# A change to a kernel

A Trainium2 kernel in Tile. Each change is traced through the code before it is run; then its result is given, and at the end why.

## The inputs

From the reference program:

~~~python
D_MODEL = 1024
BATCH = 1
SEQ = 256
DEPTH = 2
N_MIXERS = 2
HEAD_DIM = 64
MEM_LEN = 256
MEM_HEADS = 4
MEM_WIDTH = MEM_HEADS * HEAD_DIM
MIX_WIDTH = D_MODEL - MEM_WIDTH
CONV_WIDTH = 31
MOBA_HEADS = MIX_WIDTH // HEAD_DIM
MOBA_BLOCK = 256
MOBA_TOPK = 3
Q_CHUNK = 64
N_GROUPS = 4
EXPERTS_PER_GROUP = 8
EXPERT_TOPK = 2
D_EXPERT = 512
LN_EPS = 1e-5
DEEPNORM_ALPHA = (2 * DEPTH) ** 0.25
DEEPNORM_BETA = (8 * DEPTH) ** -0.25
N_CONV_LAYERS = (DEPTH + 1) // 2
N_MOBA_LAYERS = DEPTH // 2
ROPE_THETA = 10000.0
NORM_EPS = 1e-6
Q_BLOCK = 128
BIG = 1e9
NSA_HEADS = 8
NSA_KV_GROUPS = 2
NSA_HEADS_PER_GROUP = NSA_HEADS // NSA_KV_GROUPS
CMP_BLOCK = 32
CMP_STRIDE = 16
CMP_HIDDEN = 256
SLC_BLOCK = 64
SLC_TOPK = 16
WINDOW = 512
NSA_WIDTH = NSA_HEADS * HEAD_DIM
NSA_KV_WIDTH = NSA_KV_GROUPS * HEAD_DIM
DIFF_HEADS = 4
DIFF_QK_WIDTH = DIFF_HEADS * 2 * HEAD_DIM
DIFF_V_DIM = 2 * HEAD_DIM
DIFF_WIDTH = DIFF_HEADS * DIFF_V_DIM
SGU_CHUNK = 128
SGU_GROUPS = 4
SGU_WIDTH = 512
def setup_inputs(seed=0):
    out = dict(first_inputs(seed))
    for name, value in second_inputs(seed + 1).items():
        if name != "x":
            out[name + "_2"] = value
    return out
def setup_inputs(seed=0):
    import zlib
    import numpy as np
    out = dict(_drawn_inputs(seed))
    spreads = {}
    factors = {'conv_ln_g': 5.135,
     'conv_ln_b': 3.993,
     'b_rg': 7.473,
     'b_re': 5.455,
     'cmp_pos_k_2': 34.195,
     'cmp_pos_v_2': 3.013,
     'diff_lk1_2': 5.392,
     'diff_lk2_2': 22.432,
     'sgu_norm_2': 7.36,
     'b_merge_2': 8.0,
     'diff_subln_2': 2.715}
    for name, (base, spread) in spreads.items():
        noise = np.random.default_rng([zlib.crc32(name.encode()), seed]).standard_normal(out[name].shape)
        drawn = base * np.exp(spread * noise) if base else spread * noise
        out[name] = __import__('jax').numpy.asarray(drawn.astype(out[name].dtype))
    for name, factor in factors.items():
        out[name] = (out[name] * factor).astype(out[name].dtype)
    return out
~~~

## The kernel

This version passes the check below. Parts that the changes do not touch are left out, as marked.

~~~python
import math
from contextlib import ExitStack
import numpy as np
import concourse.bass as bass
import concourse.tile as tile
from concourse import mybir
from concourse._compat import with_exitstack
F32 = mybir.dt.float32
F32R = mybir.dt.float32r
I32 = mybir.dt.int32
AF = mybir.ActivationFunctionType
OP = mybir.AluOpType
AX = mybir.AxisListType
P = 128
T = 256
D = 1024
KD = D // P
DEPTH = 2
ALPHA = (2 * DEPTH) ** 0.25
LN_EPS = 1e-5
NORM_EPS = 1e-6
SCALE = 64 ** -0.5
NEG = -1e30
NG, NE, FE = 4, 8, 512
CAP = 64
D_FF = 2816
N_CMP = 15
C_ID, C_UP, C_IOTA, C_RS, C_FREQ, C_N1 = 0, 128, 256, 384, 420, 421
C_TRI, C_ROT, C_M01, C_MNEG, C_HM, C_SEL, C_N = 421, 677, 805, 837, 869, 877, 907
def make_consts():
    c = np.zeros((P, C_N), np.float32)
    i = np.arange(P)
    c[:, C_ID:C_ID + P] = np.eye(P)
    for p in range(P):
        half = (p % 64) < 32
        c[p + 32 if half else p - 32, C_ROT + p] = -1.0 if half else 1.0
    c[:, C_UP:C_UP + P] = i[:, None] < i[None, :]
    c[:, C_TRI + P:C_TRI + 2 * P] = np.where(i[None, :] <= i[:, None], 0.0, NEG)
    c[:, C_IOTA:C_IOTA + P] = i[None, :]
    n = np.arange(16)
    for a in range(2):
        ok = (16 * n + 31)[None, :] <= (i + a * P)[:, None]
        ok[:, N_CMP:] = False
        c[:, C_M01 + 16 * a:C_M01 + 16 * a + 16] = ok
        c[:, C_MNEG + 16 * a:C_MNEG + 16 * a + 16] = np.where(ok, 0.0, NEG)
    c[:, C_HM:C_HM + 8] = (i // 16)[:, None] == np.arange(8)[None, :]
    c[:60, C_SEL:C_SEL + 30] = (np.arange(60) % 30)[:, None] == np.arange(30)[None, :]
    c[:72, C_RS:C_RS + 36] = (np.arange(72) % 36)[:, None] == np.arange(36)[None, :]
    freq = (10000.0 ** (-np.arange(32, dtype=np.float64) / 32)).astype(np.float32)
    c[:, C_FREQ] = freq[i % 32]
    return c
ROW = {"ln1_g": 0, "ln1_b": 8, "ln2_g": 16, "ln2_b": 24, "sgu_b": 32, "b_r": 36}
N_ROW = 38
V_DWB, V_LNG, V_LNB, V_BM, V_SUB, V_SN = 0, 6, 12, 18, 66, 68
N_V = 76
class Unit:
    def __init__(self, tiles, nk, n):
        self.tiles, self.nk, self.n, self.pieces, self.gate = tiles, nk, n, None, None
class Kern:
    def __init__(self, ctx, tc, a, out):
        self.ctx, self.tc, self.nc, self.a, self.out = ctx, tc, tc.nc, a, out
        self.dbg = {}
        ep = ctx.enter_context
        self.cp = ep(tc.tile_pool(name="cp", bufs=1))
        self.wp = ep(tc.tile_pool(name="wp", bufs=RAW_BUFS))
        self.hp = ep(tc.tile_pool(name="hp", bufs=HL_BUFS))
        self.pp = ep(tc.tile_pool(name="pp", bufs=4, space=bass.MemoryType.PSUM))
        self.n = 0
        self.cold = False
        self.nraw, self.rx = 0, None
        self.nhl, self.hx = 0, None
    def phase(self, es, name):
        self.sp = es.enter_context(self.tc.tile_pool(name="sp_" + name, bufs=2))
    def uid(self, s):
        self.n += 1
        return f"{s}_{self.n}"
    def ps(self, name="ps"):
        return self.pp.tile([P, 512], F32, tag="pd", name=self.uid(name))
    def pa(self, name="pa"):
        return self.pp.tile([P, 512], F32, tag="pa", name=self.uid(name))
    def small(self, shape, name="sm", dt=F32, tag=None, bufs=None):
        return self.sp.tile(shape, dt, tag=tag or name, name=self.uid(name), bufs=bufs)
    def dump(self, name, ap):
        if name in self.dbg:
            self.nc.sync.dma_start(self.dbg[name], ap)
    def raw(self):
        if self.cold:
            return self.rx.tile([P, RAW_SIZE], F32, tag="rawx", name=self.uid("raw"), bufs=RX_BUFS)
        self.nraw += 1
        if self.rx and self.nraw % (RAW_BUFS + RX_BUFS) >= RAW_BUFS:
            return self.rx.tile([P, RAW_SIZE], F32, tag="rawx", name=self.uid("raw"), bufs=RX_BUFS)
        return self.wp.tile([P, RAW_SIZE], F32, tag="raw", name=self.uid("raw"))
    def load_unit(self, srcs, nk, kd=None):
# ... lines 94 to 96 left out
        for k0 in range(0, nk, kt):
            k1 = min(nk, k0 + kt)
            t = self.raw()[:, :(k1 - k0) * n].rearrange("p (k n) -> p k n", n=n)
            step = kd or k1 - k0
# ... lines 101 to 108 left out
    def load_cols(self, w, cols, kd=None):
        wv = w.rearrange("(k p) n -> p k n", p=P)
        return self.load_unit([wv[:, :, c0:c1] for c0, c1 in cols], w.shape[0] // P, kd)
    def load_rows(self, w, nk, mapping="k p"):
        return self.load_unit([w.rearrange("(k p) n -> p k n" if mapping == "k p" else "(p k) n -> p k n", p=P)], nk)
    def split(self, unit, eng=None):
        if unit.pieces:
            return unit.pieces
        n = unit.n
        step = max(1, HL_SIZE // n)
        unit.pieces = res = []
        for b0, b1, t in unit.tiles:
            for k0 in range(b0, b1, step):
                k1 = min(b1, k0 + step)
                src = t[:, k0 - b0:k1 - b0, :]
                pool, bufs = self.hp, 1 if self.cold else None
                self.nhl += 1
                if self.hx and self.nhl % (HL_BUFS + HX_BUFS) >= HL_BUFS:
                    pool, bufs = self.hx, HX_BUFS
                hi = pool.tile([P, HL_SIZE], F32R, tag="hl", name=self.uid("whi"), bufs=bufs)
                hi = hi[:, :(k1 - k0) * n].rearrange("p (k n) -> p k n", n=n)
                lo = pool.tile([P, HL_SIZE], F32R, tag="lo", name=self.uid("wlo"), bufs=bufs)
                lo = lo[:, :(k1 - k0) * n].rearrange("p (k n) -> p k n", n=n)
                if unit.gate is None:
                    self.nc.scalar.activation(hi, src, AF.Copy)
                else:
                    self.nc.scalar.activation(hi, src, AF.Identity, scale=unit.gate)
# ... lines 136 to 138 left out
        return res
    def split_act(self, hi, lo, src, scale=None):
        if scale is None:
            self.nc.scalar.activation(hi, src, AF.Copy)
            self.nc.vector.tensor_tensor(lo, src, hi.bitcast(F32), op=OP.subtract)
        else:
            self.nc.scalar.activation(hi, src, AF.Identity, scale=scale)
            self.nc.vector.scalar_tensor_tensor(lo, src, scale, hi.bitcast(F32), OP.mult, OP.subtract)
    def mm(self, out, lhsT, rhs, start, stop):
        self.nc.tensor.matmul(out, lhsT, rhs, start=start, stop=stop)
    def fm(self, unit, xh, xl, banks, eng=None):
        nk, nc_ = unit.nk, unit.n // P
        for k0, k1, hi, lo in self.split(unit, eng):
            self.fm_part(k0, k1, hi, lo, nk, nc_, xh, xl, banks)
    def fm_part(self, k0, k1, hi, lo, nk, nc_, xh, xl, banks):
        for c in range(nc_):
            o = banks[c // 2][:, (c % 2) * T:(c % 2) * T + T]
            cs = slice(c * P, (c + 1) * P)
            for k in range(k0, k1):
                h, w = hi[:, k - k0, cs], lo[:, k - k0, cs]
                self.mm(o, h, xh[:, k, :], k == 0 and c % 2 == 0, False)
                self.mm(o, h, xl[:, k, :], False, False)
                self.mm(o, w, xh[:, k, :], False, k == nk - 1 and (c % 2 == 1 or c == nc_ - 1))
    def tmm(self, unit, xh, xl, outs, first=True, last=True, tt_outer=False, eng=None, last_first=False, tts=(0, 1)):
        pieces = list(self.split(unit, eng))
        if last_first:
            pieces = pieces[-1:] + pieces[:-1]
        k_first, k_last = pieces[0][0], pieces[-1][1] - 1
        def part(tt, k0, k1, hi, lo):
            ts = slice(tt * P, (tt + 1) * P)
            for k in range(k0, k1):
                st, en = first and k == k_first, last and k == k_last
                for o, cs in outs[tt]:
                    self.mm(o, xh[:, k, ts], hi[:, k - k0, cs], st, False)
                for o, cs in outs[tt]:
                    self.mm(o, xh[:, k, ts], lo[:, k - k0, cs], False, False)
                for o, cs in outs[tt]:
                    self.mm(o, xl[:, k, ts], hi[:, k - k0, cs], False, en)
# ... lines 177 to 184 left out
    def rsqrt_cols(self, out, a):
        V = self.nc.vector
        n = a.shape[1]
        h = self.small([P, n], f"rc_h{n}", bufs=3)
        t = self.small([P, n], f"rc_t{n}", bufs=3)
        V.tensor_scalar(out.bitcast(I32), a.bitcast(I32), -0.5, float(0x5F3759DF), OP.mult, OP.add)
        V.tensor_scalar(h, a, -0.5, None, OP.mult)
        for _ in range(3):
# ... lines 193 to 198 left out
    def rsqrt(self, v, n):
        nc = self.nc
        y = self.small([P, n], f"rs_y{n}", bufs=1 if n > 64 else 3)
        t = self.small([P, n], f"rs_t{n}", bufs=1 if n > 64 else 3)
        nc.vector.tensor_scalar(y.bitcast(I32), v.bitcast(I32), -0.5, float(0x5F3759DF), OP.mult, OP.add)
        for _ in range(3):
            nc.vector.scalar_tensor_tensor(t, v, -0.5, y, OP.mult, OP.mult)
            nc.vector.tensor_tensor(t, t, y, op=OP.mult)
            nc.vector.scalar_tensor_tensor(y, t, 1.5, y, OP.add, OP.mult)
        return y
    def row_bcast(self, out, r, stop=True):
        for c in range(0, out.shape[1], 256):
            o = out[:, c:min(c + 256, out.shape[1])]
            sel = self.ident[0:N_ROW, r:r + 1].to_broadcast([N_ROW, P])
            self.mm(o, sel, self.rows[:, 0:o.shape[1]], True, stop)
            r += 1
    def transpose(self, out, in_):
        k = in_.shape[0]
        self.nc.tensor.transpose(out, in_, self.ident[:k, :k])
    def setup(self):
        nc, a, cp = self.nc, self.a, self.cp
        self.c = cp.tile([P, C_N1], F32, name="consts")
        nc.scalar.dma_start(self.c[:, 0:P], a["consts"][:, 0:P])
        self.ident = self.c[:, C_ID:C_ID + P]
        self.ones = cp.tile([P, P], F32, name="ones")
        nc.gpsimd.memset(self.ones, 1.0)
        self.one = cp.tile([P, 1], F32, name="one")
        nc.gpsimd.memset(self.one, 1.0)
        self.mv2 = cp.tile([P, 2, 2], F32, name="mv2")
        self.rs2 = cp.tile([P, 2], F32, name="rs2")
    def load_vecs(self):
        nc, a, cp = self.nc, self.a, self.cp
        q = nc.gpsimd
        tmp = self.hp.tile([P, HL_SIZE], F32, tag="hl", name="vrows")
        self.vrows = v, dw, pv = tmp[:N_V, 768:896], tmp[:31, 0:768], tmp[:64, 896:1024]
        nc.scalar.dma_start(dw, a["conv_dw_w"][0])
        for r, n, src in ((V_DWB, 6, a["conv_dw_b"]), (V_LNG, 6, a["conv_ln_g"]), (V_LNB, 6, a["conv_ln_b"])):
            nc.scalar.dma_start(v[r:r + n, :], src.rearrange("o (r c) -> (o r) c", c=P))
        for r, n, src in ((V_BM, 48, a["b_merge_2"]),
                          (V_SUB, 2, a["diff_subln_2"]), (V_SN, 8, a["sgu_norm_2"])):
            q.dma_start(v[r:r + n, :], src.rearrange("o (r c) -> (o r) c", c=P))
        for i, nm in enumerate(("cmp_pos_k_2", "cmp_pos_v_2")):
            q.dma_start(pv[32 * i:32 * i + 32, :], a[nm].rearrange("l (c j) d -> (l c) (j d)", j=2))
        self.rows = cp.tile([N_ROW, 256], F32, name="rows")
        nc.gpsimd.memset(self.rows, 0.0)
        for nm in ("ln1_g", "ln1_b", "ln2_g", "ln2_b"):
            q.dma_start(self.rows[ROW[nm]:ROW[nm] + 8, :], a[nm].rearrange("l (c n) -> (l c) n", n=256))
# ... lines 246 to 250 left out
    def setup_conv_vecs(self):
        nc = self.nc
        v, dw, pv = self.vrows
        self.dw = self.hx.tile([P, 6, 31], F32, name="dw")
        self.cvec = self.hx.tile([P, 18], F32, name="cvec")
        t = self.ps("dps")
        for c in range(6):
            self.transpose(t[:, c * 32:c * 32 + 31], dw[:, c * P:(c + 1) * P])
        self.transpose(t[:, 192:210], v[:18, :])
        nc.vector.tensor_copy(self.dw, t[:, :192].rearrange("p (c j) -> p c j", j=32)[:, :, :31])
        nc.vector.tensor_copy(self.cvec, t[:, 192:210])
    def setup_vecs(self):
        nc, cp = self.nc, self.cp
        v, dw, pv = self.vrows
        self.vec = cp.tile([P, N_V], F32, name="vec")
        t = self.ps("vps")
        self.transpose(t[:, :N_V], v)
        self.transpose(t[:, 128:192], pv)
        nc.vector.tensor_copy(self.vec, t[:, :N_V])
        self.pos = cp.tile([P, 64], F32, name="cpos")
        nc.vector.tensor_copy(self.pos, t[:, 128:192])
    def transposed_split(self, x, pool, tag, bufs=None):
        xh = pool.tile([P, KD, T], F32R, tag=tag, bufs=bufs, name=self.uid("xTh"))
        xl = pool.tile([P, KD, T], F32R, tag=tag, bufs=bufs, name=self.uid("xTl"))
        for k2 in range(0, KD, 2):
            t = self.ps("xT")
            for k in (k2, k2 + 1):
                for tt in range(2):
                    o = (k - k2) * T + tt * P
                    src = x[tt] if isinstance(x, list) else x[:, tt]
                    self.transpose(t[:, o:o + P], src[:, k * P:(k + 1) * P])
            self.split_act(xh[:, k2:k2 + 2, :], xl[:, k2:k2 + 2, :], t.rearrange("p (k t) -> p k t", k=2))
        return xh, xl
    def ln_stats(self, x, mv, rstd):
        V = self.nc.vector
        for tt in range(2):
            st = self.small([P, 2, 6], "ln_st")
            for h in range(2):
                V.bn_stats(st[:, h, :], x[:, tt, h * 512:(h + 1) * 512])
            V.bn_aggr(mv[:, tt], st)
            var = self.small([P, 1], "ln_var")
            V.tensor_scalar(var, mv[:, tt, 1:2], LN_EPS, None, OP.add)
            self.rsqrt_cols(rstd[:, tt:tt + 1], var)
    def ln_rows(self, grow, brow):
        gb = [self.pa("lng"), self.pa("lng"), self.pa("lnb"), self.pa("lnb")]
        for h in range(2):
            self.row_bcast(gb[h], grow + 2 * h)
            self.row_bcast(gb[2 + h], brow + 2 * h)
        return gb
    def ln_apply(self, x, mv, rstd, gb, rows_first=False):
        V = self.nc.vector
        for t0, h0 in (((0, None), (1, None)) if rows_first else ((None, 0), (None, 1))):
            for i in range(2):
                tt, h = (t0, i) if h0 is None else (i, h0)
                s = slice(h * 512, (h + 1) * 512)
                V.scalar_tensor_tensor(x[:, tt, s], x[:, tt, s], mv[:, tt, 0:1], gb[h], OP.subtract, OP.mult)
            for i in range(2):
                tt, h = (t0, i) if h0 is None else (i, h0)
                s = slice(h * 512, (h + 1) * 512)
                V.scalar_tensor_tensor(x[:, tt, s], x[:, tt, s], rstd[:, tt:tt + 1], gb[2 + h], OP.mult, OP.add)
    def layernorm(self, x, grow, brow):
        gb = self.ln_rows(grow, brow)
        mv, rstd = self.small([P, 2, 2], "ln_mv"), self.small([P, 2], "ln_rstd")
        self.ln_stats(x, mv, rstd)
        self.ln_apply(x, mv, rstd, gb)
    def rms_rstd(self, x, tt, n):
        nc = self.nc
        ss = self.small([P, 2], "rms_ss", bufs=4)
        for h in range(2):
            m = n // 2
            junk = self.small([P, 512], "ropet", tag="t2", bufs=T2_BUFS)
            nc.scalar.activation(junk[:, :m], x[:, tt, h * m:(h + 1) * m], AF.Square, accum_out=ss[:, h:h + 1])
        v = self.small([P, 1], "rms_v", bufs=4)
        nc.vector.tensor_scalar(v, ss[:, 0:1], ss[:, 1:2], n * NORM_EPS, OP.add, OP.add)
        r = self.small([P, 1], "rms_r", bufs=4)
        self.rsqrt_cols(r, v)
        return r
    def softmax_rows(self, sc, mask, n):
        nc = self.nc
        e = self.small([P, T], "att_e", bufs=4)
# ... lines 331 to 341 left out
    def attention_pair(self, jobs, out, first, last, causal):
        nc = self.nc
        V = nc.vector
# ... lines 345 to 351 left out
        for j, sc in zip(jobs, scs):
# ... lines 353 to 365 left out
        for sc, es in zip(scs, ess):
# ... lines 367 to 385 left out
    def causal_mask(self, tt):
        return self.tri[:, P:2 * P] if tt == 0 else self.tri
    def memory_attention(self, qT, yh, yl):
        for c in range(2):
            jobs = []
            for hh in range(2):
                r = slice(hh * 64, hh * 64 + 64)
                h = 2 * c + hh
                jobs.append(dict(rows=r, q=qT[r, c, :], k=self.memK[r, c, :], gate=None,
                                 v=lambda kb, h=h: self.memV[:, kb, h * 64:(h + 1) * 64]))
            o = self.attention_pair(jobs, None, True, True, False)
            self.split_act(yh[:, 6 + c, :], yl[:, 6 + c, :], o[:, :T])
    def mem_kv(self, pool):
# ... lines 399 to 403 left out
        self.memK = self.fb.tile([P, 2, T], F32, name="memK")
        self.memV = self.fb.tile([P, 2, T], F32, name="memV")
        unit = self.load_cols(a["w_mem_kv"], [(0, 512)])
        tk = self.ps("mk")
        tv = self.ps("mv")
# ... lines 409 to 419 left out
    def out_proj(self, l, yh, yl, x):
        nc = self.nc
        for n2 in range(2):
            unit = self.load_cols(self.a["w_o"][l], [(n2 * 512, n2 * 512 + 512)])
            o = [self.ps("wo") for _ in range(2)]
            self.tmm(unit, yh, yl, [[(o[t], slice(0, 512))] for t in range(2)], tt_outer=n2 == 1, last_first=l == 0)
            for tt in range(2):
                s = x[:, tt, n2 * 512:(n2 + 1) * 512]
                nc.vector.scalar_tensor_tensor(s, s, ALPHA, o[tt], OP.mult, OP.add)
        self.layernorm(x, ROW["ln1_g"] + 4 * l, ROW["ln1_b"] + 4 * l)
    def mixer_conv(self, x):
        nc, a = self.nc, self.a
        with ExitStack() as es:
            self.phase(es, "conv")
            big = self.hx = es.enter_context(self.tc.tile_pool(name="mc", bufs=1))
            a8 = es.enter_context(self.tc.tile_pool(name="mc8", bufs=4))
            xh, xl = self.transposed_split(x, a8, "a8")
            hp = big.tile([P, 6, T + 30], F32, tag="hpad", name="hpad")
            nc.gpsimd.memset(hp[:, :, 0:30], 0.0)
            cv = big.tile([P, 6, T], F32, tag="cv", name="cv")
            w = a["conv_w_in"][0]
            qm = big.tile([P, 2, T], F32, tag="qm", name="qm0")
            ptmp = big.tile([P, T], F32, tag="ptmp", name="ptmp")
            self.setup_conv_vecs()
            onesc = big.tile([P, P], F32, name="onesc")
# ... lines 445 to 455 left out
            def pool_taps(out, c, j0):
                G = nc.gpsimd
                G.tensor_scalar(out, hp[:, c, j0:j0 + T], self.dw[:, c, j0:j0 + 1],
                                self.cvec[:, V_DWB + c:V_DWB + c + 1], OP.mult, OP.add)
                for j in range(j0 + 1, 31):
                    G.tensor_tensor(ptmp, hp[:, c, j:j + T], self.dw[:, c, j:j + 1].to_broadcast([P, T]), op=OP.mult)
                    G.tensor_tensor(out, out, ptmp, op=OP.add)
# ... lines 463 to 499 left out
            yh = a8.tile([P, KD, T], F32R, tag="a8", name="yh0")
            yl = a8.tile([P, KD, T], F32R, tag="a8", name="yl0")
# ... lines 502 to 506 left out
            sq = big.tile([P, 6, T], F32, tag="hpad", name="sq")
# ... lines 508 to 531 left out
    def expert_unit(self, l, e, which):
        g, j = divmod(e, NE)
        if which < 2:
            return self.load_rows(self.a["w_gate" if which == 0 else "w_up"][l, g, j], 8, "p k" if e or which else "k p")
        return self.load_rows(self.a["w_down"][l, g, j], 4, "p k")
    def route(self, l, x, r, m2):
        nc, a = self.nc, self.a
        V = nc.vector
        iota = self.c[:, C_IOTA:C_IOTA + P]
        ((_, _, wt),) = self.load_unit([a["w_rg"][l].rearrange("(k p) n -> p k n", p=P),
                                        a["w_re"][l].rearrange("(k p) n -> p k n", p=P)], KD).tiles
        wr = self.hp.tile([P, HL_SIZE], F32R, tag="hl", name=self.uid("wr"))[:, :KD * 72].rearrange("p (k n) -> p k n", k=KD)
# ... lines 544 to 549 left out
        lt = m2.tile([72, T], F32, name=self.uid("lgT"), tag="pgt")
# ... lines 551 to 556 left out
        L = lg[:, 0:72].rearrange("p (t n) -> p t n", t=2)
        gl, el = L[:, :, 0:4], L[:, :, 4:36]
        scratch = m2.tile([P, FE], F32, name=self.uid("scratch"), tag="up", bufs=1)
        used = [0]
        def st(shape, name):
            if name in ("key", "ccomb", "flag", "rg", "go") or len(shape) == 2:
                return r.tile(shape, F32, name=self.uid(name), tag=name)
            c0 = used[0]
            used[0] = c1 = c0 + math.prod(shape[1:])
            assert c1 <= FE
            t = scratch[:, c0:c1]
            if len(shape) == 3:
                return t.rearrange("p (a b) -> p a b", a=shape[1])
            return t.rearrange("p (a b c) -> p a b c", a=shape[1], b=shape[2]) if len(shape) == 4 else t
        def first_max(v, n, name):
            m = st([P, 2], name + "m")
            V.tensor_reduce(m, v, AX.X, OP.max)
            eq = st([P, 2, n], name + "e")
            mb = m.unsqueeze(2).to_broadcast([P, 2, n])
            V.tensor_tensor(eq, v, mb, op=OP.is_ge)
            V.tensor_tensor(eq, eq, ioff[:, :, :n], op=OP.mult)
            i = st([P, 2], name + "i")
            V.tensor_reduce(i, eq, AX.X, OP.min)
            oh = st([P, 2, n], name + "o")
            V.tensor_tensor(oh, ioff[:, :, :n], i.unsqueeze(2).to_broadcast([P, 2, n]), op=OP.is_equal)
            return m, oh
# ... lines 583 to 586 left out
        V.tensor_tensor(ge, gl, gm.unsqueeze(2).to_broadcast([P, 2, 4]), op=OP.subtract)
# ... lines 588 to 602 left out
        V.tensor_tensor(d, m2, m1, op=OP.subtract)
# ... lines 604 to 607 left out
        V.tensor_tensor(w1, w1, gw, op=OP.mult)
        w2 = st([P, 2], "w2")
        V.tensor_tensor(w2, w1, d, op=OP.mult)
        wi = st([P, 2, 8], "wi")
        wj = st([P, 2, 8], "wj")
        V.tensor_tensor(wi, o1, w1.unsqueeze(2).to_broadcast([P, 2, 8]), op=OP.mult)
        V.tensor_tensor(wj, o2, w2.unsqueeze(2).to_broadcast([P, 2, 8]), op=OP.mult)
        V.tensor_tensor(wi, wi, wj, op=OP.add)
        V.tensor_tensor(wj, o1, o2, op=OP.add)
# ... lines 617 to 642 left out
        val = r.tile([P, 2, 32, 4], F32R, name=self.uid("val"), tag="val")
# ... lines 644 to 657 left out
        ni = r.tile([P, 1], I32, name=self.uid("ni"), tag="ni")
        V.tensor_copy(ni, ncold)
        ccomb = st([P, 2, 32], "ccomb")
        V.tensor_tensor(ccomb, comb, cold, op=OP.mult)
        self.dump("key", key)
        return dict(key=key, rg=rg, oh=oh, val=val, ccomb=ccomb, flag=flag, ni=ni, xT=(xTh, xTl))
    def moe(self, l, x, following):
        nc, a = self.nc, self.a
        with ExitStack() as es:
            self.phase(es, f"moe{l}")
            mp = es.enter_context(self.tc.tile_pool(name=f"moe_{l}", bufs=1))
            xh = mp.tile([P, 2, KD, P], F32R, tag="xh", name=self.uid("xh"))
            xl = mp.tile([P, 2, KD, P], F32R, tag="xl", name=self.uid("xl"))
            with self.tc.tile_pool(name=f"moe2_{l}", bufs=2) as m2:
                R = self.route(l, x, mp, m2)
# ... lines 673 to 681 left out
            with self.tc.tile_pool(name=f"cold_{l}", bufs=2) as m2:
# ... lines 683 to 692 left out
    def hot_experts(self, l, x, xh, xl, R, m2):
        nc = self.nc
        V = nc.vector
        iota = self.c[:, C_IOTA:C_IOTA + P]
        NX = NG * NE
        st = [dict() for _ in range(NX)]
        grp = [dict() for _ in range(NG)]
        def gather(e0):
            g = e0 // NE
            pd = m2.tile([P, 2, 2, 2, CAP], F32R, tag="pd", name=self.uid("pd"), bufs=1)
# ... lines 703 to 706 left out
            xg = m2.tile([P, KD, 2, P], F32R, tag="xg", name=self.uid("xg"))
# ... lines 708 to 719 left out
            gs = m2.tile([P, 2, 4], F32, tag="gs", name=self.uid("gs"), bufs=3)
            V.tensor_copy(gs, gv[:, :8].rearrange("p (e n) -> p e n", n=4))
            cs = m2.tile([P, 2], F32, tag="cs", name=self.uid("cs"), bufs=3)
# ... lines 723 to 725 left out
            if e0 % NE == 0:
                pg = m2.tile([P, 2, P], F32, tag="pg", name=self.uid("pg"), bufs=1)
# ... lines 728 to 730 left out
                pgt = m2.tile([P, 2, P], F32, tag="pgt", name=self.uid("pgt"), bufs=2)
# ... lines 732 to 736 left out
        def product(e, i):
            t = self.ps("gu")
            for k0, k1, hi, lo in self.split(self.expert_unit(l, e, i), {(0, 1): (nc.gpsimd, nc.gpsimd, nc.gpsimd, nc.gpsimd), (1, 0): (nc.gpsimd, nc.gpsimd, None, nc.gpsimd)}.get((e, i))):
                for k in range(k0, k1):
                    self.mm(t, st[e]["xg"][:, k, :], hi[:, k - k0, :], k == 0, False)
                    self.mm(t, st[e]["xg"][:, k, :], lo[:, k - k0, :], False, k == KD - 1)
            s = m2.tile([P, FE], F32, tag="up" if i else f"gate{e % 2}", name=self.uid("gus"), bufs=1)
            nc.scalar.activation(s, t, AF.Copy)
            st[e][i] = s
        def hidden(e):
            gu = []
            for i in range(2):
# ... lines 749 to 755 left out
                S = m2.tile([P, P], F32, tag=f"S{i}", name=self.uid("S"))
# ... lines 757 to 764 left out
            hh, hl = (m2.tile([P, FE], F32R, tag=t, name=self.uid(t), bufs=1) for t in ("hh", "hlo"))
            sg = m2.tile([P, FE], F32, tag=f"gate{e % 2}", name=self.uid("sg"), bufs=1)
# ... lines 767 to 770 left out
        def down(e):
# ... lines 772 to 789 left out
            for h in range(2):
                fs = m2.tile([P, 512], F32, tag="hlo" if h else "hh", name=self.uid("fs"), bufs=1)
# ... lines 792 to 794 left out
                    t = self.ps("sc")
                    self.mm(t, g["pgt"][:, tt], fs, True, True)
                    V.tensor_tensor(x[:, tt, s], x[:, tt, s], t, op=OP.add)
        def dense_gate():
            o = [self.pa("dgu") for _ in range(2)]
            self.tmm(self.expert_unit(l, 0, 0), *R["xT"], [[(o[t], slice(0, FE))] for t in range(2)], eng=nc.gpsimd)
            st[0][0] = []
            for tt in range(2):
                s = m2.tile([P, FE], F32, tag=f"gate{tt}", name=self.uid("dgs"), bufs=1)
                nc.scalar.activation(s, o[tt], AF.Copy)
                st[0][0].append(s)
# ... lines 806 to 818 left out
    def cold_experts(self, l, x, xh, xl, R, m2, stats):
        nc, a, tc = self.nc, self.a, self.tc
        V = nc.vector
# ... lines 822 to 824 left out
        with tc.For_i(0, n):
            oh = m2.tile([P, 32], F32, tag="coh", name=self.uid("coh"))
            io = m2.tile([P, 32], F32, tag="cio", name=self.uid("cio"))
            ei = m2.tile([P, 1], F32, tag="cei", name=self.uid("cei"))
            V.tensor_scalar(io, iota, -64.0, None, OP.add)
            V.tensor_tensor(oh, io, flag, op=OP.mult)
            V.tensor_reduce(ei, oh, AX.X, OP.min)
            V.tensor_scalar(oh, io, ei, None, OP.is_equal)
            V.tensor_tensor(flag, flag, oh, op=OP.subtract)
            eint = m2.tile([P, 1], I32, tag="cint", name=self.uid("cint"))
            V.tensor_scalar(eint, ei, 64.0, None, OP.add)
            cw = m2.tile([P, 2], F32, tag="ccw", name=self.uid("ccw"))
            cx = m2.tile([P, 2, 32], F32, tag="ccx", name=self.uid("ccx"))
# ... lines 838 to 842 left out
            for xx in (xh, xl):
                t8 = m2.tile([P, KD, T], F32R, tag="xg", name=self.uid("cxT"))
                for k2 in range(0, KD, 2):
                    t = self.ps("cxT")
                    for k in (k2, k2 + 1):
                        for tt in range(2):
                            o = (k - k2) * T + tt * P
                            self.transpose(t[:, o:o + P], xx[:, tt, k, :].bitcast(F32))
                    nc.scalar.activation(t8[:, k2:k2 + 2, :], t.rearrange("p (k t) -> p k t", k=2), AF.Copy)
                xt.append(t8)
            sg = [m2.tile([P, FE], F32, tag="sg", name=self.uid("csg")) for _ in range(2)]
# ... lines 854 to 862 left out
            hs = m2.tile([P, 2, 4, T], F32R, tag="xg", name=self.uid("chs"))
# ... lines 864 to 880 left out
    def mixer_moba(self, x):
        nc, a = self.nc, self.a
        with ExitStack() as es:
            self.phase(es, "moba")
            big = self.hx = es.enter_context(self.tc.tile_pool(name="mb", bufs=1))
            b2 = es.enter_context(self.tc.tile_pool(name="mb2", bufs=2))
            self.tri = big.tile([P, 2 * P], F32, name="tri")
            nc.gpsimd.dma_start(self.tri, a["consts"][:, C_TRI:C_TRI + 2 * P])
            xh, xl = self.transposed_split(x, b2, "xT")
            yh = big.tile([P, KD, T], F32R, name="yh1")
            yl = big.tile([P, KD, T], F32R, name="yl1")
            w = a["moba_w_in"][0]
            v = big.tile([P, 2, 768], F32, name="mv")
            qm = big.tile([P, 2, T], F32, name="qm1")
            qk = []
            for u in range(3):
                unit = self.next.pop(0) if u == 0 else self.load_cols(w, [(u * 256, u * 256 + 256), (768 + u * 256, 1024 + u * 256)])
                b = [self.ps("q"), self.ps("k")]
                self.fm(unit, xh, xl, b, nc.gpsimd if u == 0 else None)
                q = b2.tile([P, 2, T], F32, tag="q", name=self.uid("q"))
                kt = b2.tile([P, 2, T], F32, tag="k", name=self.uid("k"))
                nc.scalar.activation(q, b[0].rearrange("p (c t) -> p c t", c=2), AF.Copy)
                nc.vector.tensor_copy(kt, b[1].rearrange("p (c t) -> p c t", c=2))
                if u == 0:
# ... lines 905 to 907 left out
                    for t in range(2):
                        nc.scalar.activation(v[:, t, 0:512], b[t], AF.Copy)
                if u == 1:
                    self.setup_lambda()
                    unit = self.load_cols(w, [(2304, 2560), (2048, 2304)])
                    b = [self.ps("qm"), self.ps("v")]
                    self.fm_tm(unit, xh, xl, b[0], b[1])
                    nc.scalar.activation(qm, b[0].rearrange("p (c t) -> p c t", c=2), AF.Copy)
                    nc.vector.tensor_copy(v[:, :, 512:768], b[1].rearrange("p (c t) -> p c t", c=2))
                for i in range(2):
                    c = 2 * u + i
                    jobs = []
                    for hh in range(2):
                        r = slice(hh * 64, hh * 64 + 64)
                        h = 2 * c + hh
                        jobs.append(dict(rows=r, q=q[r, i, :], k=kt[r, i, :], gate=None,
                                         v=lambda kb, h=h: v[:, kb, h * 64:(h + 1) * 64]))
                    o = self.attention_pair(jobs, None, True, True, True)
                    self.split_act(yh[:, c, :], yl[:, c, :], o[:, :T])
            self.memory_attention(qm, yh, yl)
            self.out_proj(1, yh, yl, x)
    def fm_tm(self, unit, xh, xl, bf, bt):
        for k0, k1, hi, lo in self.split(unit):
            self.fm_part(k0, k1, hi, lo, KD, 2, xh, xl, [bf])
            for tt in range(2):
                ts = slice(tt * P, (tt + 1) * P)
                o = bt[:, tt * T:(tt + 1) * T]
                for k in range(k0, k1):
                    self.mm(o, xh[:, k, ts], hi[:, k - k0, 256:512], k == 0 and tt == 0, False)
                    self.mm(o, xh[:, k, ts], lo[:, k - k0, 256:512], False, False)
                    self.mm(o, xl[:, k, ts], hi[:, k - k0, 256:512], False, k == KD - 1 and tt == 1)
    def setup_rope(self, pool):
        nc = self.nc
        V = nc.vector
        t1, t2 = (self.small([P, 512], "angles", tag="t2", bufs=T2_BUFS) for _ in range(2))
        pi = t1[0:1, 0:T].bitcast(I32)
        nc.gpsimd.dma_start(pi, self.a["positions_2"])
        pf = t1[0:1, T:2 * T]
        V.tensor_copy(pf, pi)
        pb = self.ps("posb")
        self.mm(pb[:, :T], self.ones[0:1, :], pf, True, True)
        ang, kq = t2[:, 0:T], t2[:, T:2 * T]
        V.tensor_scalar(ang, pb[:, :T], self.c[:, C_FREQ:C_FREQ + 1], None, OP.mult)
        magic = 12582912.0
        V.tensor_scalar(kq, ang, 1.0 / (2 * math.pi), magic, OP.mult, OP.add)
        V.tensor_scalar(kq, kq, magic, None, OP.subtract)
        c1 = 6.28125
        c2 = float(np.float32(round((2 * math.pi - c1) * 2 ** 20) / 2 ** 20))
        c3 = 2 * math.pi - c1 - c2
        for cc in (c1, c2, c3):
            V.scalar_tensor_tensor(ang, kq, -cc, ang, OP.mult, OP.add)
        pim = 3.1415925
        V.tensor_scalar(ang, ang, pim, -pim, OP.min, OP.max)
        self.cos = pool.tile([P, T], F32, name="cos")
        self.sin = pool.tile([P, T], F32, name="sin")
        nc.scalar.activation(self.sin, ang, AF.Sin)
        V.tensor_scalar(kq, ang, -1.0, None, OP.mult)
        V.tensor_tensor(ang, ang, kq, op=OP.max)
        V.tensor_scalar(ang, ang, -1.0, math.pi / 2, OP.mult, OP.add)
        nc.scalar.activation(self.cos, ang, AF.Sin)
    def setup_lambda(self):
        nc, cp = self.nc, self.cp
        V = nc.vector
        with self.tc.tile_pool(name="rope", bufs=1) as rp:
            lq = rp.tile([64, 2, 4], F32, name="lq")
            for i, nm in enumerate(("diff_lq1_2", "diff_lq2_2", "diff_lk1_2", "diff_lk2_2")):
                nc.gpsimd.dma_start(lq[:, :, i], self.a[nm].rearrange("l d -> d l"))
            pr = rp.tile([64, 2, 2], F32, name="lpr")
            V.tensor_tensor(pr, lq[:, :, 0:2], lq[:, :, 2:4], op=OP.mult)
            t = self.ps("lam")
            self.mm(t[:, 0:4], self.ones[0:64, :], pr, True, True)
            le = rp.tile([P, 2, 2], F32, name="le")
            nc.scalar.activation(le, t[:, 0:4].rearrange("p (l i) -> p l i", l=2), AF.Exp)
            self.lam = cp.tile([P, 2], F32, name="lam")
            V.tensor_tensor(self.lam, le[:, :, 0], le[:, :, 1], op=OP.subtract)
            self.sub = cp.tile([P, 2], F32, name="sub")
            for l in range(2):
                li = 0.8 - 0.6 * math.exp(-0.3 * l)
                V.tensor_scalar(self.lam[:, l:l + 1], self.lam[:, l:l + 1], li, None, OP.add)
                V.tensor_scalar(self.sub[:, l:l + 1], self.vec[:, V_SUB + l:V_SUB + l + 1], 1.0 - li, None, OP.mult)
            self.bmh = cp.tile([P, 48], F32, name="bmh")
            V.tensor_scalar(self.bmh, self.vec[:, V_BM:V_BM + 48], 0.5, None, OP.mult)
    def rope(self, dst, bank):
        nc = self.nc
        self.rope_sb(dst, bank)
    def rope_sb(self, dst, raw):
        V = self.nc.vector
        rot = self.pa("rot")
        hi, lo = (self.small([P, 512], "ropein", F32R, tag="t2", bufs=T2_BUFS) for _ in range(2))
        self.split_act(hi, lo, raw)
        self.mm(rot, self.rot, hi, True, False)
        self.mm(rot, self.rot, lo, False, True)
        tmp = self.small([P, 512], "ropet", tag="t2", bufs=T2_BUFS)
        b = [P, 2, T]
        V.tensor_tensor(tmp.rearrange("p (c t) -> p c t", c=2), rot.rearrange("p (c t) -> p c t", c=2),
                        self.sin.unsqueeze(1).to_broadcast(b), op=OP.mult)
        V.tensor_tensor(dst, raw.rearrange("p (c t) -> p c t", c=2), self.cos.unsqueeze(1).to_broadcast(b), op=OP.mult)
        V.tensor_tensor(dst, dst, tmp.rearrange("p (c t) -> p c t", c=2), op=OP.add)
    def normed_transposed(self, x, g, pool):
        nc = self.nc
        gs = []
        for h in range(2):
            gs.append(self.small([P, 512], "rms_g", tag="t2", bufs=T2_BUFS))
            nc.sync.dma_start(gs[h], g[h * 512:h * 512 + 512].partition_broadcast(P))
        xs = pool.tile([P, 2, D], F32, tag="mixed", name=self.uid("xs"))
        hh = pool.tile([P, KD, T], F32R, tag="hTh", name=self.uid("hTh"))
        hl = pool.tile([P, KD, T], F32R, tag="hTl", name=self.uid("hTl"))
        def steps():
            for tt in range(2):
                r = self.rms_rstd(x, tt, D)
                nc.vector.tensor_scalar(r, r, math.sqrt(D), None, OP.mult)
                ts = slice(tt * P, (tt + 1) * P)
                for h in range(2):
# ... lines 1021 to 1030 left out
    def compress_blocks(self, l, i, bank, pool):
        nc, a = self.nc, self.a
        V = nc.vector
        B = self.small([P, 16, 2, N_CMP], "cB", tag="t2", bufs=T2_BUFS)
        for g in range(2):
            src = bank[g * 64:(g + 1) * 64, i * T:(i + 1) * T].rearrange("p (m c j) -> p j c m", c=8, j=2)
            for j in range(2):
                r = slice(j * 64, j * 64 + 64)
                for c1 in range(2):
                    pc = 32 * i + 16 * l + 8 * c1
                    V.tensor_tensor(B[r, 8 * c1:8 * c1 + 8, g, :], src[:, j, :, c1:c1 + N_CMP],
                                    self.pos[r, pc:pc + 8].unsqueeze(2).to_broadcast([64, 8, N_CMP]), op=OP.add)
        n = 2 * N_CMP
        Bs = pool.tile([P, 16, 2 * n], F32R, tag="a4", name=self.uid("cBs"))
# ... lines 1045 to 1064 left out
    def block2_layer(self, l, x):
        nc, a, tc = self.nc, self.a, self.tc
        V = nc.vector
        w = a["w_in_2"][l]
        with ExitStack() as es:
            self.phase(es, f"b2_{l}")
            s1 = self.hx = es.enter_context(tc.tile_pool(name=f"s1_{l}", bufs=1))
            s4 = es.enter_context(tc.tile_pool(name=f"s4_{l}", bufs=A4_BUFS))
            def a4(shape, name, dt=F32):
                return s4.tile(shape, dt, tag="a4", name=self.uid(name))
            hh, hl, norm = self.normed_transposed(x, a["attn_norm_2"][l], s1)
            mixed = s1.tile([P, KD, T], F32, tag="mixed", name=self.uid("mixed"))
# ... lines 1077 to 1151 left out
            kd = s1.tile([P, 2, 2, T], F32, tag="kd", name=self.uid("kd"))
# ... lines 1153 to 1164 left out
            w2 = s1.tile([P, 2, 2, 64], F32, tag="w2k", name=self.uid("w2k"))
# ... lines 1166 to 1171 left out
            kbd = s1.tile([P, 2, 2, 16], F32, tag="kbd", name=self.uid("kbd"))
# ... lines 1173 to 1179 left out
            vsw = s1.tile([P, 2, 256], F32, tag="vsw", name=self.uid("vsw"))
            gt = s1.tile([P, 24, 2], F32, tag="gt", name=self.uid("gt"))
# ... lines 1182 to 1191 left out
            w2v = s1.tile([P, 2, 64], F32, tag="w2v", name=self.uid("w2v"))
# ... lines 1193 to 1196 left out
            vc = s1.tile([P, 64], F32, tag="vc", name=self.uid("vc"))
            V.tensor_copy(vc, t[:, 0:64])
            vbd = s1.tile([P, 8, 64], F32, tag="vbd", name=self.uid("vbd"))
# ... lines 1200 to 1230 left out
            pcT = s1.tile([P, T], F32, tag="pcT", name=self.uid("pcT"))
# ... lines 1232 to 1310 left out
            mh = s1.tile([P, KD, T], F32R, tag="hTh", name=self.uid("mh"))
            ml = s1.tile([P, KD, T], F32R, tag="hTl", name=self.uid("ml"))
# ... lines 1313 to 1346 left out
            def ffn1(u):
                f0, f1 = f0s[u]
                b1 = [self.ps("f1") for _ in range((f1 - f0) // 256)]
                self.fm(self.load_cols(a["w_ffn1_2"][l], [(f0, f1)]), hh, hl, b1, nc.gpsimd if u < 2 else None)
                gates[u] = a4([P, 4, T], "fsg")
                for i, b in enumerate(b1):
                    nc.scalar.activation(gates[u][:, 2 * i:2 * i + 2, :], b.rearrange("p (c t) -> p c t", c=2), AF.Silu)
            def ffn3(u):
                f0, f1 = f0s[u]
                b3 = [self.ps("f3") for _ in range((f1 - f0) // 256)]
                self.fm(self.load_cols(a["w_ffn3_2"][l], [(f0, f1)]), hh, hl, b3)
                fh, fl = prods[u] = a4([P, 4, T], "fh", F32R), a4([P, 4, T], "fl", F32R)
                for i, b in enumerate(b3):
                    s = gates[u][:, 2 * i:2 * i + 2, :]
                    V.tensor_tensor(s, s, b.rearrange("p (c t) -> p c t", c=2), op=OP.mult)
                    self.split_act(fh[:, 2 * i:2 * i + 2, :], fl[:, 2 * i:2 * i + 2, :], s)
            def ffn2(u):
                f0, f1 = f0s[u]
                self.tmm(self.load_rows(a["w_ffn2_2"][l, f0:f1, :], (f1 - f0) // P), *prods[u],
                         [[(acc[t][h], slice(h * 512, h * 512 + 512)) for h in range(2)] for t in range(2)],
                         first=u == 0, last=u == nu - 1, tt_outer=u == nu - 1)
# ... lines 1368 to 1379 left out
    def finish(self, x, pool):
        nc = self.nc
        h = pool.tile([P, 2, D], F32, tag="mixed", name="fin")
# ... lines 1383 to 1393 left out
RAW_BUFS, RX_BUFS, RAW_SIZE = 12, 11, 1024
CONV_PE, CONV_POOL = (2, 4), (0,)
CONV_TAPS = {4: 16}
HL_SIZE, HL_BUFS, HX_BUFS = 1024, 6, 1
A4_BUFS = 7
T2_BUFS = 5
@with_exitstack
def tile_kernel(ctx: ExitStack, tc: tile.TileContext, *args, upto=99):
# ... lines 1402 to 1406 left out
    def stop():
        nc.sync.dma_start(out[0].rearrange("(t p) d -> p t d", p=P), x)
    xp = ctx.enter_context(tc.tile_pool(name="xp", bufs=1))
    k.setup()
    x = xp.tile([P, 2, D], F32, name="x")
# ... lines 1412 to 1417 left out
    k.fb = fbs.enter_context(tc.tile_pool(name="fb", bufs=1))
# ... lines 1419 to 1429 left out
    k.b2 = ctx.enter_context(tc.tile_pool(name="b2", bufs=1))
    k.c2 = k.b2.tile([P, C_N - C_N1], F32, name="consts2")
    nc.sync.dma_start(k.c2, a["consts"][:, C_N1:])
    k.tri = k.c2[:, 0:2 * P]
    k.rot = k.b2.tile([P, P], F32R, name="rot")
# ... lines 1435 to 1438 left out
_INS = ['x', 'mem', 'w_mem_kv', 'conv_w_in', 'conv_dw_w', 'conv_dw_b', 'conv_ln_g', 'conv_ln_b', 'moba_w_in', 'w_o',
# ... lines 1440 to 1444 left out
_OUTS = [((1, 256, 1024), 'float32')]
def kernel(**inputs):
# ... lines 1447 to 1453 left out
    for name in _INS + ["consts"]:
        a = make_consts() if name == "consts" else _np.ascontiguousarray(inputs[name])
        arrays[f"in_{name}_dram"] = a
        args.append(nc.dram_tensor(f"in_{name}_dram", a.shape, _mybir.dt.from_np(a.dtype), kind="ExternalInput").ap())
    for i, (shape, dtype) in enumerate(_OUTS):
        dt = _mybir.dt.from_np(_np.dtype(dtype))
        args.append(nc.dram_tensor(f"out_{i}_dram", shape, dt, kind="ExternalOutput").ap())
# ... lines 1461 to 1466 left out
~~~

## The check

Each version is built for the chip and then run in the instruction-level simulator with its race detector on. The run must end, and the outputs must be finite and agree with the reference within bounds. A version can fail by a data race, a semaphore race, a deadlock, NaN or inf, wrong values, a read of memory that it has not written, or a refusal by the build. The simulator fills memory that was never written with NaN and refuses most reads of bytes that still belong to an earlier tile. Tile gives a tile its slot at its first write; tiles of one tag take their slots in the order in which the code first writes them, while other ready work may be reordered; a deadlock over slots is found when the kernel is built. The race detector takes semaphore waits and drains, with what follows from them, as order. Queue order serves between TensorE's matmuls and transposes, except in the row-tile case below; on another engine it does not order a compute instruction's write after an earlier compute instruction's read, whatever the distance. It also counts as data races, when nothing orders them, two engines on one PSUM bank and 32-partition quadrant, reads included; two matmuls from different row tiles of one tiling mode into one bank and quadrant; and two Pool instructions in which different Q7 cores both read or both write the same 16 partitions, the cores being counted from each operand's start partition. A wait on an engine's compute instruction covers its earlier compute instructions. Most reads of SBUF or PSUM bytes last written under another tensor's name are refused, padding included.

## Change 1, to the kernel above

~~~diff
--- before.py
+++ after.py
@@ -26,7 +26,7 @@
 D_FF = 2816
 N_CMP = 15
 C_ID, C_UP, C_IOTA, C_RS, C_FREQ, C_N1 = 0, 128, 256, 384, 420, 421
-C_TRI, C_ROT, C_M01, C_MNEG, C_HM, C_SEL, C_N = 421, 677, 805, 837, 869, 877, 907
+C_TRI, C_ROT, C_M01, C_MNEG, C_HM, C_SEL, C_M32, C_N = 421, 677, 805, 837, 869, 877, 907, 1419
 def make_consts():
     c = np.zeros((P, C_N), np.float32)
     i = np.arange(P)
@@ -48,6 +48,8 @@
     c[:72, C_RS:C_RS + 36] = (np.arange(72) % 36)[:, None] == np.arange(36)[None, :]
     freq = (10000.0 ** (-np.arange(32, dtype=np.float64) / 32)).astype(np.float32)
     c[:, C_FREQ] = freq[i % 32]
+    for b in range(4):
+        c[32 * b:32 * b + 32, C_M32 + P * b:C_M32 + P * b + P] = np.arange(32)[:, None] == (i % 32)[None, :]
     return c
 ROW = {"ln1_g": 0, "ln1_b": 8, "ln2_g": 16, "ln2_b": 24, "sgu_b": 32, "b_r": 36}
 N_ROW = 38
@@ -220,8 +222,9 @@
         self.c = cp.tile([P, C_N1], F32, name="consts")
         nc.scalar.dma_start(self.c[:, 0:P], a["consts"][:, 0:P])
         self.ident = self.c[:, C_ID:C_ID + P]
-        self.ones = cp.tile([P, P], F32, name="ones")
-        nc.gpsimd.memset(self.ones, 1.0)
+        ones = cp.tile([P, 1], F32, name="ones")
+        nc.gpsimd.memset(ones, 1.0)
+        self.ones = ones.to_broadcast([P, P])
         self.one = cp.tile([P, 1], F32, name="one")
         nc.gpsimd.memset(self.one, 1.0)
         self.mv2 = cp.tile([P, 2, 2], F32, name="mv2")
@@ -908,6 +911,7 @@
                     for t in range(2):
                         nc.scalar.activation(v[:, t, 0:512], b[t], AF.Copy)
                 if u == 1:
+                    self.setup_angles()
                     self.setup_lambda()
                     unit = self.load_cols(w, [(2304, 2560), (2048, 2304)])
                     b = [self.ps("qm"), self.ps("v")]
@@ -936,35 +940,44 @@
                     self.mm(o, xh[:, k, ts], hi[:, k - k0, 256:512], k == 0 and tt == 0, False)
                     self.mm(o, xh[:, k, ts], lo[:, k - k0, 256:512], False, False)
                     self.mm(o, xl[:, k, ts], hi[:, k - k0, 256:512], False, k == KD - 1 and tt == 1)
-    def setup_rope(self, pool):
+    def setup_angles(self):
         nc = self.nc
         V = nc.vector
-        t1, t2 = (self.small([P, 512], "angles", tag="t2", bufs=T2_BUFS) for _ in range(2))
-        pi = t1[0:1, 0:T].bitcast(I32)
-        nc.gpsimd.dma_start(pi, self.a["positions_2"])
-        pf = t1[0:1, T:2 * T]
-        V.tensor_copy(pf, pi)
-        pb = self.ps("posb")
-        self.mm(pb[:, :T], self.ones[0:1, :], pf, True, True)
-        ang, kq = t2[:, 0:T], t2[:, T:2 * T]
-        V.tensor_scalar(ang, pb[:, :T], self.c[:, C_FREQ:C_FREQ + 1], None, OP.mult)
-        magic = 12582912.0
-        V.tensor_scalar(kq, ang, 1.0 / (2 * math.pi), magic, OP.mult, OP.add)
-        V.tensor_scalar(kq, kq, magic, None, OP.subtract)
-        c1 = 6.28125
-        c2 = float(np.float32(round((2 * math.pi - c1) * 2 ** 20) / 2 ** 20))
-        c3 = 2 * math.pi - c1 - c2
-        for cc in (c1, c2, c3):
-            V.scalar_tensor_tensor(ang, kq, -cc, ang, OP.mult, OP.add)
-        pim = 3.1415925
-        V.tensor_scalar(ang, ang, pim, -pim, OP.min, OP.max)
-        self.cos = pool.tile([P, T], F32, name="cos")
-        self.sin = pool.tile([P, T], F32, name="sin")
-        nc.scalar.activation(self.sin, ang, AF.Sin)
-        V.tensor_scalar(kq, ang, -1.0, None, OP.mult)
-        V.tensor_tensor(ang, ang, kq, op=OP.max)
-        V.tensor_scalar(ang, ang, -1.0, math.pi / 2, OP.mult, OP.add)
-        nc.scalar.activation(self.cos, ang, AF.Sin)
+        n = T // 4
+        self.sincos = self.cp.tile([P, 2, n], F32, name="sincos")
+        with self.tc.tile_pool(name="rope", bufs=1) as rp:
+            pi = rp.tile([P, n], I32, name="posi")
+            for b in range(4):
+                src = self.a["positions_2"][0, n * b:n * b + n]
+                nc.gpsimd.dma_start(pi[32 * b:32 * b + 32, :], src.partition_broadcast(32))
+            ang = rp.tile([P, n], F32, name="ang")
+            kq = rp.tile([P, n], F32, name="kq")
+            V.tensor_copy(kq, pi)
+            V.tensor_scalar(ang, kq, self.c[:, C_FREQ:C_FREQ + 1], None, OP.mult)
+            magic = 12582912.0
+            V.tensor_scalar(kq, ang, 1.0 / (2 * math.pi), magic, OP.mult, OP.add)
+            V.tensor_scalar(kq, kq, magic, None, OP.subtract)
+            c1 = 6.28125
+            c2 = float(np.float32(round((2 * math.pi - c1) * 2 ** 20) / 2 ** 20))
+            c3 = 2 * math.pi - c1 - c2
+            for cc in (c1, c2, c3):
+                V.scalar_tensor_tensor(ang, kq, -cc, ang, OP.mult, OP.add)
+            pim = 3.1415925
+            V.tensor_scalar(ang, ang, pim, -pim, OP.min, OP.max)
+            nc.scalar.activation(self.sincos[:, 0], ang, AF.Sin)
+            V.tensor_scalar(kq, ang, -1.0, None, OP.mult)
+            V.tensor_tensor(ang, ang, kq, op=OP.max)
+            V.tensor_scalar(ang, ang, -1.0, math.pi / 2, OP.mult, OP.add)
+            nc.scalar.activation(self.sincos[:, 1], ang, AF.Sin)
+    def setup_rope(self, pool):
+        t = self.ps("rope")
+        tv = t.rearrange("p (s b n) -> p s b n", s=2, b=4)
+        for b in range(4):
+            c = C_M32 - C_N1 + P * b
+            self.mm(tv[:, :, b, :], self.c2[:, c:c + P], self.sincos, True, True)
+        sc = pool.tile([P, 512], F32, name="sc")
+        self.nc.scalar.activation(sc, t, AF.Copy)
+        self.sin, self.cos = sc[:, 0:T], sc[:, T:2 * T]
     def setup_lambda(self):
         nc, cp = self.nc, self.cp
         V = nc.vector
~~~

### Trace

1. The diff, hunk by hunk.
- Hunk 1: adds `C_M32` = 907 and raises `C_N` from 907 to 1419. `consts2` is `[P, C_N - C_N1]`, so it grows from 486 to 998 columns in pool `b2`.
- Hunk 2: fills columns 907 to 1418 with four 128-column selector blocks.
- Hunk 3: `self.ones` becomes a `[P, 1]` tile seen through `to_broadcast([P, P])`, in pool `cp`.
- Hunk 4: `mixer_moba` calls `setup_angles()` at `u == 1`, before `setup_lambda()`.
- Hunk 5: `setup_angles` builds `sincos` `[P, 2, 64]` in `cp` with a scratch pool named "rope" (`posi`, `ang`, `kq`). `setup_rope` does four matmuls into one "pd" bank and one ScalarE copy into `sc`. The two "t2" tiles, `posb`, `cos` and `sin` go.

2. Selector values. For block b, rows 32b to 32b+31 hold `arange(32)[:, None] == (i % 32)[None, :]`, shape `[32, 128]`. So M_b[k, m] is 1 where k = 32b + (m % 32), and the other rows stay 0 from `np.zeros`. Last column: 907 + 384 + 128 = 1419 = `C_N`. In `c2` the offset is `C_M32 - C_N1 + P * b` = 486, 614, 742, 870, and the last block ends at 998, the width of `c2`. The DMA `k.c2 <- a["consts"][:, C_N1:]` writes all 998 columns under the name `consts2`. The older offsets are unchanged.

3. Positions. `n` = 64. The old code loaded `positions_2` into `[1, 256]`, so `[0, n*b : n*b+n]` is valid: b=0 reads tokens 0 to 63 into partitions 0 to 31, b=2 reads 128 to 191 into 64 to 95, b=3 reads 192 to 255 into 96 to 127. Both sides are I32, so there is no cast. The Trainium skill's DMA page allows a source that repeats. The four destinations are disjoint and together cover `posi`, so `V.tensor_copy(kq, pi)` reads only written bytes, after waits that Tile generates on the four DMAs.

4. Angles. `ang[p, j]` = pos[64·(p//32) + j] · freq[p % 32], because `c[:, C_FREQ] = freq[i % 32]`. The read of `self.c[:, 420:421]` moves earlier, from `setup_rope` to the MoBA mixer. Is it written by then? `setup` loads only columns 0 to 127; the load of the rest is left out. `route` reads `self.c[:, C_IOTA:...]` at columns 256 to 383 in the layer 0 `moe`, whose call order is in `tile_kernel`, left out. The printed lines show no separate late load of column 420, and this point stays open on unseen lines.

5. Reuse of `kq` and `ang`. `kq` first holds the float positions, is read by the multiply, and is then overwritten by the rounding step on the same engine. `ang` is read by ScalarE's first `Sin` and rewritten by `V.tensor_tensor(ang, ang, kq, op=OP.max)`. Both are tile accesses outside any critical section, and Tile tracks write-after-read. All VectorE operands start at partition 0. The range reduction is the old one line for line, with |ang| ≤ π, so π/2 − |ang| lies within ±π/2. `sincos[:, 0]` and `sincos[:, 1]` are both written in full.

6. The four matmuls. `tv` views 512 columns as s=2, b=4, n=64, so column = 256s + 64b + j. b=0 writes 0 to 63 and 256 to 319; b=1 writes 64 to 127 and 320 to 383; b=3 writes 192 to 255 and 448 to 511. The union is all 512 columns, one bank. Does `start=True` on each one spoil the earlier ones? The Trainium skill's PSUM page states that the first-matmul flag clears the written-bits of the bank and leaves the data. Each group is a single matmul and nothing accumulates afterwards, so the earlier columns survive. K = 128 for all four, so they share one row tile and queue order serves. Output and moving operand both have 2 × 64 elements, and both inputs are F32.

7. Values. out[m, s, b, j] = sincos[32b + m % 32, s, j] = f_s(pos[64b + j] · freq[m % 32]). With t = 64b + j, `sc[:, 0:T]` is sin(pos[t] · freq[m % 32]) and `sc[:, T:2*T]` is the cosine, as the old `sin` and `cos` held. Example: m=40, t=130 gives b=2, j=2, row 72, whose frequency is freq[8] = freq[40 % 32]. The product is a 0/1 selection of finite values. One ScalarE copy reads the bank after the matmuls, and no VectorE read shares it. `rope_sb` applies `unsqueeze(1).to_broadcast` to 2-D slices of `sc`, which have the same shape `[128, 256]`.

8. The broadcast `ones`. `memset` writes the whole column. `setup_lambda` uses `self.ones[0:64, :]` as the stationary operand: shape `[64, 128]`, partition step one row, free step 0, every element 1.0. `row_bcast` passes a stationary F32 operand of the same form. The Trainium skill's SBUF page asks that dim 0 carry the partitions, which holds. Other uses of `self.ones` may lie in lines left out (`route`, `mixer_conv` around `onesc`); a read there still returns 1.0.

9. Space. In `cp`, `ones` drops from 512 to 4 bytes before padding and `sincos` adds 512 bytes, so the net is one padded column. The scratch pool needs 3 × 256 = 768 bytes in the MoBA phase and closes before `setup_lambda` opens its own "rope" pool. `setup_lambda` runs per call with that name, and two pools of one name now follow each other without overlap; tile names differ. The Trainium skill does not say whether pool names must be unique. `sc` is 2048 bytes, equal to `cos` plus `sin`. `c2` grows by 512 × 4 = 2048 bytes and lives through the second block. The total cannot be formed, since some of those allocations are left out. Shrinking `ones` suggests that space is tight.

10. Slots and removed waits. `setup_rope` still takes one "pd" tile, released after the copy. Two "t2" allocations vanish, which only eases that tag. `sincos` has its own tag in a one-buffer pool. ScalarE's `Sin` now falls between `Exp` calls, which costs table loads that the compiler places.

11. Weighing. No fault is certain. The values match the old tables, every new tile is written before it is read, and the PSUM flags are sound. The possible faults, in the order met, are at build time: the 2048 extra bytes of `c2`, the repeated pool name, and the zero-step `ones` in unseen uses. After those comes the earlier read of column 420. The riskiest new access is the strided four-matmul write into one bank, closed by `True, True` on disjoint columns. The forecast is that the version passes, with a build refusal as the main alternative.

Verdict before the run: it passes the check (chance of passing: 66 in 100).

### Result

The version passed the check.

## Why change 1 passed

A near version failed with a data race:

~~~text
PsumBankConflict: PSUM bank conflict (core 0): PE WRITE(rope_4144_16046) and the earlier PE WRITE(rope_4144_16046) both use PSUM bank 3, partitions 0-31, and nothing orders them: the earlier instruction is PE instruction #6876 and engine PE is only synchronized with PE instructions through #6851. PSUM collision: two Tensor Engine matmuls from different row tiles (stationary operands at SBUF partitions 0 and 32, tiling mode 32x128) write the same PSUM bank quadrant (partitions 0-127 and 0-127) without ordering. The PE array runs different row tiles of one tiling mode concurrently; on trn2 this is NRT error 1004 (PSUM_COLLISION) at 4 or more fp32 columns per matmul and silently wrong sums at 1 [cut]
~~~

From that version to this one:

~~~diff
--- before.py
+++ after.py
@@ -27,5 +27,5 @@
 N_CMP = 15
 C_ID, C_UP, C_IOTA, C_RS, C_FREQ, C_N1 = 0, 128, 256, 384, 420, 421
-C_TRI, C_ROT, C_M01, C_MNEG, C_HM, C_SEL, C_M32, C_N = 421, 677, 805, 837, 869, 877, 907, 1035
+C_TRI, C_ROT, C_M01, C_MNEG, C_HM, C_SEL, C_M32, C_N = 421, 677, 805, 837, 869, 877, 907, 1419
 def make_consts():
     c = np.zeros((P, C_N), np.float32)
@@ -49,5 +49,6 @@
     freq = (10000.0 ** (-np.arange(32, dtype=np.float64) / 32)).astype(np.float32)
     c[:, C_FREQ] = freq[i % 32]
-    c[:, C_M32:C_M32 + P] = (i % 32)[:, None] == (i % 32)[None, :]
+    for b in range(4):
+        c[32 * b:32 * b + 32, C_M32 + P * b:C_M32 + P * b + P] = np.arange(32)[:, None] == (i % 32)[None, :]
     return c
 ROW = {"ln1_g": 0, "ln1_b": 8, "ln2_g": 16, "ln2_b": 24, "sgu_b": 32, "b_r": 36}
@@ -973,6 +974,6 @@
         tv = t.rearrange("p (s b n) -> p s b n", s=2, b=4)
         for b in range(4):
-            r = slice(32 * b, 32 * b + 32)
-            self.mm(tv[:, :, b, :], self.c2[r, C_M32 - C_N1:C_M32 - C_N1 + P], self.sincos[r], True, True)
+            c = C_M32 - C_N1 + P * b
+            self.mm(tv[:, :, b, :], self.c2[:, c:c + P], self.sincos, True, True)
         sc = pool.tile([P, 512], F32, name="sc")
         self.nc.scalar.activation(sc, t, AF.Copy)
~~~

The exposed place is `setup_rope`, where four matmuls write one PSUM bank, `t = self.ps("rope")`, each over partitions 0 to 127. The deciding rule stands in the check and in the Trainium skill's page "PSUM — Partial Sum Buffer": matmuls from different row tiles of one tiling mode must not write one bank and quadrant unordered; queue order does not serve between them.

The line `self.mm(tv[:, :, b, :], self.c2[:, c:c + P], self.sincos, True, True)` keeps it right. Both operands start at partition 0 with K = 128, so all four matmuls share one row tile. The ones in each `C_M32` block pick 32 partitions and its zero rows drop the other 96, at a cost of 512 constant columns instead of 128.

The near version sliced `self.c2[r, ...]` and `self.sincos[r]` with `r = slice(32 * b, 32 * b + 32)`, giving K = 32 at partitions 0, 32, 64 and 96. Its message names stationary operands at partitions 0 and 32, mode 32x128, both writing `rope_4144_16046` in bank 3: the slices of b = 0 and b = 1. Their columns are disjoint, which does not help, since the collision goes by bank and quadrant. Each writes 128 columns, above the message's threshold of 4 for error 1004 on trn2 (not run on a chip).

The trace in hindsight. Step 6 decided it: "K = 128 for all four, so they share one row tile". Step 11 credited `True, True` on disjoint columns instead; the near version has both and failed, so the unsliced operands are what close the bank conflict.



Steps 4, 8 and 9 rested on left-out lines. The pass settles, for the build and simulator, column 420 being loaded in time, the 2048 extra bytes of `c2`, the repeated name "rope" and the broadcast `ones`.

To carry over. When a change puts several matmuls into one PSUM tile, check the start partition and K of each one's operands: slices at different 32-partition starts are different row tiles and, in one tiling mode and with nothing ordering them, collide in a shared bank and quadrant even on disjoint columns, while full-height operands with zero rows stay in one row tile.
